# A change to a kernel

A Trainium2 kernel in raw Bass. Each change is traced through the code before it is run; then its result is given, and at the end why.

## The inputs

From the reference program:

~~~python
D_MODEL = 1024
BATCH = 1
SEQ = 256
DEPTH = 2
CTX_LEN = 256
GRID_W = 64
Q_BLOCK = 128
ROPE_THETA = 10000.0
EPS = 1e-6
F_GROUPS = 4
F_GROUP_DIM = 128
F_WIDTH = F_GROUPS * F_GROUP_DIM
MLA_HEADS = 8
MLA_Q_RANK = 256
MLA_KV_RANK = 256
MLA_NOPE_DIM = 64
MLA_ROPE_DIM = 32
MLA_QK_DIM = MLA_NOPE_DIM + MLA_ROPE_DIM
MLA_V_DIM = 64
MLA_WIDTH = MLA_HEADS * MLA_V_DIM
GQA_HEADS = 8
GQA_KV_HEADS = 2
GQA_GROUP = GQA_HEADS // GQA_KV_HEADS
GQA_HEAD_DIM = 64
GQA_WIDTH = GQA_HEADS * GQA_HEAD_DIM
GQA_KV_WIDTH = GQA_KV_HEADS * GQA_HEAD_DIM
N_BRANCHES = 3
D_FF = 4 * D_MODEL
N_MOD = 6
KV_COLS = MLA_KV_RANK + MLA_ROPE_DIM + 2 * GQA_KV_WIDTH
KV_SPLITS = (MLA_KV_RANK, MLA_KV_RANK + MLA_ROPE_DIM, MLA_KV_RANK + MLA_ROPE_DIM + GQA_KV_WIDTH)
REST_SPLITS = (F_WIDTH, F_WIDTH + MLA_Q_RANK, F_WIDTH + MLA_Q_RANK + GQA_WIDTH)
IN_COLS = KV_COLS + F_WIDTH + MLA_Q_RANK + GQA_WIDTH + N_BRANCHES * D_MODEL
D_FF_2 = 2816
NSA_HEADS = 8
NSA_GROUPS = 2
NSA_DH = 64
def setup_inputs(seed=0):
    out = dict(first_inputs(seed))
    for name, value in second_inputs(seed + 1).items():
        if name != "x":
            out[name + "_2"] = value
    return out
def setup_inputs(seed=0):
    import zlib
    import numpy as np
    out = dict(_drawn_inputs(seed))
    spreads = {}
    factors = {'ctx': 6.179,
     'b_ada': 4.541,
     'b_gate': 8.0,
     'mla_q_g': 8.0,
     'mla_kv_g': 8.0,
     'w_uq': 5.197,
     'w_uk': 5.846,
     'gqa_q_g': 8.0,
     'gqa_k_g': 8.0,
     'cmp_pos_k_2': 4.296,
     'gla_a_b_2': 2.969}
    for name, (base, spread) in spreads.items():
        noise = np.random.default_rng([zlib.crc32(name.encode()), seed]).standard_normal(out[name].shape)
        drawn = base * np.exp(spread * noise) if base else spread * noise
        out[name] = __import__('jax').numpy.asarray(drawn.astype(out[name].dtype))
    for name, factor in factors.items():
        out[name] = (out[name] * factor).astype(out[name].dtype)
    return out
~~~

## The kernel

This version passes the check below. Parts that the changes do not touch are left out, as marked.

~~~python
from contextlib import ExitStack, contextmanager
import concourse.bass as bass
from concourse import mybir
F32 = mybir.dt.float32
F32R = mybir.dt.float32r
ALU = mybir.AluOpType
ACT = mybir.ActivationFunctionType
AX = mybir.AxisListType.X
P = 128
D = 1024
KD = D // P
CTX, SEQ = 256, 256
TOK = CTX + SEQ
# ... lines 14 to 18 left out
HEADS, NOPE, ROPE, HD = 8, 64, 32, 64
# ... lines 20 to 28 left out
GH, DV, CHUNK = 4, 256, 64
# ... lines 30 to 34 left out
ADA_FIRST = 8
# ... lines 36 to 63 left out
def shape_constants():
# ... lines 65 to 69 left out
    c["pair"] = (i[:, None] // HD == i[None, :] // HD).astype(np.float64)
    def rotation(n):
        r = np.zeros((P, P))
        for m in range(P):
            half = n // 2
            if m % n < half:
                r[m + half, m] = -1.0
            else:
                r[m - half, m] = 1.0
        return r
    c["rot32"], c["rot64"] = rotation(ROPE), rotation(HD)
# ... lines 81 to 88 left out
    rows = np.repeat(np.arange(SEQ // grid_w), grid_w).astype(np.float32)
    cols = np.tile(np.arange(grid_w), SEQ // grid_w).astype(np.float32)
    for d_rot in (ROPE, HD):
        n = d_rot // 4
        freqs = np.float32(10000.0) ** (-np.arange(n, dtype=np.float32) / np.float32(n))
        a = np.concatenate([rows[:, None] * freqs, cols[:, None] * freqs], axis=-1).astype(np.float32)
# ... lines 95 to 100 left out
    c["eps64"] = np.full((P, 1), HD * EPS)
# ... lines 102 to 122 left out
            hot[k] = b == k
        return hot
    toeplitz = one_hot(255 - np.arange(512))
# ... lines 126 to 133 stand in the diff
        self.count = {}
        self.regs = []
        self.bank = 0
# ... lines 137 to 144 left out
    def next(self, name, n=1):
        self.count[name] = self.count.get(name, 0) + n
        return self.value(name)
    def take(self):
        b = self.bank
        self.bank = (b + 1) % BANKS
        return b, self.next(f"bank{b}")
    def again(self, b):
        return b, self.next(f"bank{b}")
    def last(self):
        b = (self.bank - 1) % BANKS
        return b, self.value(f"bank{b}")
    def panel(self):
        n = self.next("panel")
        assert self.kind() == "d"
# ... lines 160 to 162 left out
    def whole_panel(self):
        n = self.next("panel")
        assert self.kind() == "a"
        slot = (self.count["panel"] - 1) % SLOTS
        return slot, self.value("panel", SLOTS - 1, SLOTS), n
    def kind(self, ahead=0):
        j = self.count.get("panel", 0) - 1 + ahead
        return RING[j] if j < PANELS_1 else "d"
# ... lines 171 to 181 left out
        before = dict(self.count)
# ... lines 183 to 190 left out
class Chip:
    def __init__(self, nc, ctx):
# ... lines 193 to 211 left out
        at = 2 * KD * SEQ
# ... lines 213 to 232 left out
        self.ps = ctx.enter_context(nc.psum_tensor("ps", [P, BANKS, 512], F32))
# ... lines 234 to 237 left out
        self.bank_done = [sem(f"bank_done{b}") for b in range(BANKS)]
        self.bank_read = [sem(f"bank_read{b}") for b in range(BANKS)]
        self.sem = {name: sem(name) for name in (
# ... lines 241 to 244 left out
            "mods_ready", "squared_qk", "normed", "latent_rounded", "rstd_ready", "roped", "row_max", "prob_ready",
# ... lines 246 to 251 left out
    def area(self, at, *dims, rounded=False):
        n = 1
        for d in dims:
            n *= d
        v = (self.arena_r if rounded else self.arena)[:, at:at + n]
        if len(dims) == 1:
            return v
        names = "abcd"[:len(dims)]
        return v.rearrange(f"p ({' '.join(names)}) -> p {' '.join(names)}", **dict(zip(names[1:], dims[1:])))
    def split(self, hi, lo, *dims):
        return self.area(hi, *dims, rounded=True), self.area(lo, *dims, rounded=True)
    def moved(self, result):
        return self.bank_read[result[0]], result[1]
    def col(self, name):
        at, n = CONST[name]
        return self.const[:, at:at + n]
    def vec(self, name, j):
        t, r, _ = VEC[name]
# ... lines 270 to 279 left out
def cut(v, *at):
    return v[0][at], v[1][at]
ALL = slice(None)
# ... lines 283 to 289 stand in the diff
SQ, MEAN, STD, PLAIN = 0, 4096, 4608, 5120
HID, HID_HI, HID_SLOTS = 0, 4 * KD * TOK, 4
A2, A2_HI, SILU2, PLAIN2, SQ2, STD2 = 0, 5632, 11264, 12288, 16400, 18448
# ... lines 293 to 300 left out
XN, VN, TABLE, HOT, HOTC, BIAS_ROW = 0, 4096, 9216, 9344, 9856, VM
BIAS_TAKE = 14
SH1, SC1, G1, SH2, SC2, G2 = (KD * j for j in range(6))
HALVES = [(0, CTX), (CTX, TOK)]
N_VEC = len(VEC) + 2
PER_BANK = {f"bank{b}": 31 for b in range(BANKS)}
PER_LAYER = {**PER_BANK, "panel": PANELS_2, "squared": 3 * KD, "h_ready": 4 * KD, "act2_split": FT, "small_in": 48, "blocks_split": 2,
             "cmp_prob": 1, "nsa_prob": HEADS, "ob_squared": KD, "oa_split": 1, "ob_split": 2, "merged": 4}
# ... lines 309 to 326 stand in the diff
        S, ps, area = k.sem, k.ps, k.area
        ident, ones, pair = k.col("ident"), k.col("ones"), k.col("pair")
        block = ctx.enter_context(nc.Block())
        kr, kg = area(KR, TOK), area(KG, TOK)
        vg, fin = area(VG, 4, P), area(FIN, 4, TOK)
# ... lines 332 to 338 stand in the diff
        ckv_split, cq_split = k.split(CKV_HI, CKV_LO, 2, TOK), k.split(CQ_HI, CQ_LO, 2, TOK)
        rstd_kv, rstd_cq = k.rstd[:, 0:4], k.rstd[:, 4:8]
# ... lines 341 to 346 left out
        branch_split = [k.split(hi, lo, 4, TOK) for hi, lo in ((FIN_HI, FIN), (OM_HI, OM), (OG_HI, OG))]
# ... lines 348 to 352 left out
        kcmp, vcmp, hidk = area(KCMP, NCMP), area(VCMP, 2, HD), area(HIDK, 2, 2 * NCMP)
# ... lines 354 to 361 left out
        at = CONST["cos32"][0]
# ... lines 363 to 365 left out
        at = CONST["pair"][0]
# ... lines 367 to 378 left out
        def modulated(sc, sh, halves):
            return lambda kt: [(slice(*HALVES[s]), k.mods[:, sc + kt, s:s + 1], k.mods[:, sh + kt, s:s + 1])
# ... lines 381 to 392 left out
        def _(sp):
# ... lines 394 to 399 left out
            def load(s, parts):
                for j, (dst, src) in enumerate(parts):
# ... lines 402 to 404 left out
            def at(s, off, rows, cols):
                return k.ring[s][:, off:off + rows * cols].rearrange("p (k n) -> p k n", k=rows)
            def rows(w, r0=0, n=None):
# ... lines 408 to 421 left out
            for name, (t, r, n) in VEC.items():
# ... lines 423 to 425 left out
                if name in ("gqa_q_g", "gqa_k_g"):
                    for half in range(2):
                        sp.dma_start(vn[r:r + n, t, half * HD:(half + 1) * HD], src).then_inc(S["vec_in"], 16)
# ... lines 429 to 438 left out
            def modulations(first, n):
                for j in range(first, first + n):
                    ada(j // (MODS // 2), j % (MODS // 2) * 256)
            def project(l):
                w_in = rows(W["w_in"][l:l + 1])
# ... lines 444 to 457 left out
                for c in (0, 2):
                    s = slot()
                    v = at(s, 0, KD, 256)
                    load(s, [(v[:, :, j * P + a * HD:j * P + a * HD + HD],
                              w_in[:, :, 1312 + (4 * a + c + j) * HD:1312 + (4 * a + c + j + 1) * HD])
# ... lines 463 to 465 left out
                load(s, [(at(s, 0, 2, 512), rows(W["w_uk"][l:l + 1])), (at(s, 1024, 2, 512), rows(W["w_uv"][l:l + 1]))])
# ... lines 467 to 470 left out
                load(s, [(at(s, 1536, 2, 256), rows(W["w_uk"][l:l + 1])[:, :, 0:256])] + [(uqn[:, t], uq[:, t, :, 0:NOPE]) for t in range(2)]
# ... lines 472 to 479 left out
            def mix_and_mlp(l):
                lay = slice(l, l + 1)
                w_in = rows(W["w_in"][lay])
                go = W["w_go"][lay].rearrange("o (a c d) n -> a d (o c) n", a=2, d=HD)
# ... lines 484 to 488 left out
                def out_of(name, n):
                    s = slot()
                    v = at(s, 0, 4, 512)
                    load(s, [(v[HD * a:HD * a + HD], go[a][:, :, n:n + 512]) for a in range(2)]
                         if name == "w_go" else [(v, rows(W[name][lay])[:, :, n:n + 512])])
# ... lines 494 to 503 stand in the diff
                        out_of(name, n)
                for j in range(4):
                    s = slot()
                    load(s, [(at(s, 0, KD, 256), rows(W["w_o"][lay])[:, :, 256 * j:256 * j + 256])])
                feature_rows("ln1", l)
                with sp.Fori(0, 4) as i, T.loop(i, 4, {"panel": 4}):
                    for j in range(4):
                        s = slot()
                        load(s, [(at(s, 0, KD, 256), rows(W["w1"][lay])[:, :, bass.ds(i * 1024 + j * 256, 256)])])
                with sp.Fori(0, 4) as i, T.loop(i, 4, {"panel": 4}):
                    for j in range(4):
                        s = slot()
                        load(s, [(at(s, 0, 2, D), rows(W["w2"][lay])[:, bass.ds(i * 8 + 2 * j, 2), :])])
                feature_rows("ln2", l)
            def ffn(l, f):
                lay = bass.ds(l, 1)
                gate, up, down = (rows(W[f"{f}_w_{x}_2"][lay]) for x in ("gate", "up", "down"))
# ... lines 521 to 531 left out
            def second_mixer(l):
                lay = bass.ds(l, 1)
                w_in = rows(W["w_in_2"][lay])
# ... lines 535 to 538 left out
                for c in (0, 2):
                    s = slot()
                    v = at(s, 0, KD, 256)
                    load(s, [(v[:, :, j * P + a * HD:j * P + a * HD + HD],
                              w_in[:, :, (4 * a + c + j) * HD:(4 * a + c + j + 1) * HD])
                             for j in range(2) for a in range(2)])
                for g in (0, 2):
                    s = slot()
                    v = at(s, 0, KD, 256)
                    load(s, [(v[:, :, j * P + r * HD:j * P + r * HD + HD],
                              w_in[:, :, 512 + (g + j) * HD:512 + (g + j + 1) * HD]) for j in range(2) for r in range(2)])
# ... lines 550 to 553 left out
                for x in range(2):
                    sp.dma_start(w_cmp[x], rows(W[f"cmp_{'kv'[x]}_w2_2"][lay])).then_inc(S["small_in"], 16)
                for j in range(4):
                    cols(1304 + 256 * j, 256)
                    s = slot()
                    load(s, [(at(s, 0, 8, 256), rows(W[f"cmp_{'kv'[j // 2]}_w1_2"][lay])[:, 8 * (j % 2):8 * (j % 2) + 8, :])])
# ... lines 560 to 563 left out
                nsa = W["w_branch_nsa_2"][lay].rearrange("o (a c d) n -> a d (o c) n", a=2, d=HD)
                for n in (0, 512):
                    s = slot()
                    v = at(s, 0, 4, 512)
                    load(s, [(v[HD * a:HD * a + HD], nsa[a][:, :, n:n + 512]) for a in range(2)])
                cols(4392 + D + 768, 256)
                for name in ("w_branch_gla_2", "w_out_2"):
                    for j in range(4):
                        s = slot()
                        load(s, [(at(s, 0, KD, 256), rows(W[name][lay])[:, :, 256 * j:256 * j + 256])])
            for j in range(SLOTS, ADA_FIRST):
# ... lines 575 to 593 left out
        def _(pe):
            T = Tally()
            def bank():
                b, n = T.take()
                if not (isinstance(n, int) and n == 1):
                    pe.wait_ge(k.bank_read[b], n - 1)
                return b
# ... lines 601 to 608 left out
            def products(o, pairs, start=True, stop=True):
                passes = []
                for a, b in pairs:
                    passes += [(a[0], b[0]), (a[0], b[1]), (a[1], b[0])] if isinstance(a, tuple) else [(a, b)]
                for j, (lhsT, rhs) in enumerate(passes):
                    mm = pe.matmul(o, lhsT, rhs, start=start and j == 0, stop=stop and j == len(passes) - 1,
                                   skip_group_check=True)
                    if fresh[0]:
                        mm.then_inc(k.panel_begun, 1)
                        fresh[0] = False
                return mm
# ... lines 620 to 644 left out
            def flip(o, src):
                return pe.transpose(o, src, ident)
# ... lines 647 to 716 left out
            def coefficients(cols, sums, scratch, tiles):
# ... lines 718 to 731 left out
                turned = T.last()
# ... lines 733 to 743 left out
                pe.wait_ge(*k.moved(turned))
# ... lines 745 to 780 left out
            def modulate():
                before, ada["rows"] = ada["rows"], modulation()
                if before:
                    mods_turned(before, ada["group"] - 1)
                ada["group"] += 1
            def modulated_last():
                mods_turned(ada["rows"], ada["group"] - 1)
                ada["rows"] = None
# ... lines 789 to 823 left out
            def sums(cols):
# ... lines 825 to 829 left out
                for t in range(4):
                    at = slice(t * P, t * P + P)
                    mm = products(ps[:, b, t:t + 1], [(sq_ckv[:, j, at], ones[:, 0:1]) for j in range(2)])
                    if at.start >= cols.start:
                        products(ps[:, b, 4 + t:5 + t], [(sq_cq[:, j, at], ones[:, 0:1]) for j in range(2)])
                        for c in range(4):
                            o = 8 + 8 * t + 2 * c
                            mm = products(ps[:, b, o:o + 2], [(sq_qg[:, c, at], pair[:, 0:P:HD])])
# ... lines 838 to 860 left out
            def attention(l, cols):
                todo = units(l)
                n = cols.stop - cols.start
                pv = first = None
                turned = {}
                def dense(tiles):
                    w = view(panel(), 0, KD, 256)
# ... lines 868 to 876 stand in the diff
                        c0 = HALVES[half][0] + q * P
                        qs = slice(c0, c0 + P)
                        bs = [bank() for _ in range(2)]
                        for a in range(2):
                            at = slice(HD * a, HD * a + HD)
                            x, y = (qn[at, c, qs], kn[at, c, keys]) if kind == "m" else (qg[at, c, qs], kg[at, keys])
                            mm = products(ps[:, bs[a], 0:keys.stop], [(x, y)], stop=kind == "g")
                            if kind == "g":
                                mm.then_inc(k.bank_done[bs[a]], 1)
                        if kind == "m":
                            for a in range(2):
                                r0 = HD * a + ROPE * (c % 2)
# ... lines 889 to 911 stand in the diff
                        pe.wait_ge(*k.moved(first))
                        result(SEQ, [(dft1[:, t, 0:P], cos_s[:, t, :]) for t in range(2)]
                               + [(dft1[:, t, P:2 * P], nsin_s[:, t, :]) for t in range(2)])
                        first = None
                    if u in dft_steps(l):
                        half, g = dft_steps(l)[u]
# ... lines 918 to 920 left out
                        for t in range(2):
                            c0 = HALVES[half][0] + t * P
                            mm = products(ps[:, b, t * 2 * P:(t + 1) * 2 * P], [(fin[:, g, c0:c0 + P], dft_d)])
                        mm.then_inc(k.bank_done[b], 1)
                        first = T.last()
                    if u in OPENED[l]:
                        dense(2)
                    if u in FOURIER[l]:
                        w = view(panel(), 0, 4, 512)
                        if u == min(FOURIER[l]):
# ... lines 931 to 945 stand in the diff
                    for g in range(1, 3):
                        for j in range(2):
# ... lines 948 to 981 left out
            def mlp(l, cols, behind):
# ... lines 983 to 1010 left out
                for m in range(KD):
                    for j in range(2):
# ... lines 1013 to 1016 left out
                        elif m == KD - 1:
# ... lines 1018 to 1124 left out
            def in_projections():
# ... lines 1126 to 1168 left out
                turned = T.last()
# ... lines 1170 to 1183 left out
                pe.wait_ge(*k.moved(turned))
# ... lines 1185 to 1194 left out
            def sparse_attention(compressed):
# ... lines 1196 to 1204 left out
                pv, turned = None, {}
                for u in range(HEADS + 2):
# ... lines 1207 to 1240 left out
                    if u >= 2:
                        c, q = (u - 2) // 2, u % 2
                        if q == 0:
                            pv = bank()
                        pe.wait_ge(*k.moved(turned[u - 2]))
# ... lines 1246 to 1256 left out
                        if q == 1:
                            mm.then_inc(k.bank_done[pv], 1)
            def linear_attention(keys_in):
# ... lines 1260 to 1273 left out
                for n in range(NCH - 1):
                    rows = slice(CHUNK * (n % 2), CHUNK * (n % 2) + CHUNK)
                    for hp in range(2):
                        b = bank()
                        for j in range(2):
                            h = 2 * hp + j
                            mm = products(ps[:, b, j * DV:j * DV + DV],
                                          [(kst[rows, n // 2, h, :], vb[rows, n // 2, h * DV:h * DV + DV])])
# ... lines 1282 to 1306 left out
            def merge():
# ... lines 1308 to 1313 left out
                for x_split, sem, tiles in ((ob_split, "ob_split", 4), (mixed2_split, "merged", 2)):
                    for j in range(4):
                        w = view(panel(), 0, KD, 256)
                        bs = [bank() for _ in range(2)]
                        if sem == "merged" and j == 3:
                            for m, b in enumerate(bs):
# ... lines 1320 to 1337 left out
            for kt in range(KD):
                pe.wait_ge(S["final_ready"], T.next("final_ready"))
                for t in range(2):
                    at = slice(t * P, t * P + P)
                    mm = flip(ps[:, bs[2 * (kt // 4) + t], kt % 4 * P:kt % 4 * P + P], plain2[:, kt, at])
# ... lines 1343 to 1349 left out
        def _(pool):
            T = Tally()
            def low():
                s, _, _ = T.panel()
                pool.wait_ge(k.hi_ready[s], T.split_rounds(s))
                for c0 in range(0, SLOT, SLOT // 4):
# ... lines 1356 to 1362 stand in the diff
                    low()
            rest = PANELS_1 + LAYERS * PANELS_2 - T.count["panel"]
# ... lines 1365 to 1369 left out
        def _(act):
            T = Tally()
            def skip(n):
                for _ in range(n):
                    T.take()
                return T.last()
            eps, one = k.col("eps"), k.col("one")
            def split():
                while T.kind(1) == "a":
                    T.whole_panel()
                s, rounds, _ = T.panel()
                act.wait_ge(k.panel_landed[s], rounds * LAND)
                act.activation(k.ring_hi[s][:, :], k.ring[s][:, :], ACT.Copy).then_inc(k.hi_ready[s], 1)
            act.wait_ge(*k.moved(skip(1)))
            act.wait_ge(S["silu_zero"], T.next("silu_zero"))
            for s, name in enumerate(("c_ctx", "c")):
# ... lines 1386 to 1389 left out
            def modulation(group):
                b, v = T.take()
                act.wait_ge(k.bank_done[b], v)
                act.activation(k.mod_rows[group % 2], ps[:, b, :], ACT.Copy).then_inc(k.bank_read[b], 1)
            def first_norm(centred, affine):
# ... lines 1395 to 1398 left out
                modulate()
# ... lines 1400 to 1402 left out
                modulate()
                skip(2)
                modulate()
                modulate()
                modulated_last()
# ... lines 1408 to 1411 left out
            def modulate_tokens(plain, cols, affine, last=None):
                for kt in range(KD):
# ... lines 1414 to 1422 left out
                    act.activation(k.h[0][:, kt, cols], plain[:, kt, cols], ACT.Copy).then_inc(S["h_rounded"], 1)
# ... lines 1424 to 1434 left out
            def coefficients(cols, sums, scratch, tiles):
# ... lines 1436 to 1439 left out
                act.activation(scratch.strips[:, 0:n], ps[:, b, 0:n], ACT.Copy).then_inc(k.bank_read[b], 1)
                skip(1)
                turned = T.take()
# ... lines 1443 to 1452 left out
                act.activation(k.token_rows[0:nr, 0:n], ps[0:nr, b, 0:n], ACT.Copy).then_inc(k.bank_read[b], 1)
                b, v = ends
                act.wait_ge(k.bank_done[b], v)
                act.activation(token_ends[0:33, 0:n], ps[0:33, b, 0:n], ACT.Copy).then_inc(k.bank_read[b], 1)
# ... lines 1457 to 1461 left out
            def modulate():
                modulation(ada["group"])
                ada["group"] += 1
                if ada["turn"]:
                    skip(1)
                ada["turn"] = True
            def modulated_last():
                skip(1)
                ada["turn"] = False
            def project(l, cols, behind=None):
# ... lines 1472 to 1490 left out
                for x, (b, v) in zip((kr, kg), tiles[2:4]):
# ... lines 1492 to 1494 left out
                    act.activation(x, ps[:, b, 0:TOK], ACT.Copy).then_inc(k.bank_read[b], 1)
# ... lines 1496 to 1511 left out
                act.activation(vg, ps[:, b, :].rearrange("p (t c) -> p t c", t=4),
                               ACT.Copy).then_inc(k.bank_read[b], 1)
                b, v = T.take()
                act.wait_ge(k.bank_done[b], v)
                act.activation(fin[:, 0, cols], ps[:, b, 0:n], ACT.Copy).then_inc(k.bank_read[b], 1)
            def sums(cols):
                for o, w in ((std_kv, RANK), (std_kg, HD)):
# ... lines 1519 to 1528 left out
            def heads(cols):
# ... lines 1530 to 1533 left out
                for t in range(4):
                    b, v = T.take()
                    act.wait_ge(k.bank_done[b], v)
                    act.activation(vm[:, t, :], ps[:, b, 0:512], ACT.Identity, scale=rstd_kv[:, t:t + 1]).then_inc(k.bank_read[b], 1)
                split()
                for o in [qn[:, c, cols] for c in range(4)] + [qr[:, j, cols] for j in range(2)]:
                    b, v = T.take()
                    act.wait_ge(k.bank_done[b], v)
                    act.activation(o, ps[:, b, 0:n], ACT.Copy).then_inc(k.bank_read[b], 1)
                skip(len(rotated))
            def attention(l, cols):
                todo = units(l)
# ... lines 1546 to 1548 left out
                def fin_tiles(ms):
                    for m in ms:
                        b, v = T.take()
# ... lines 1552 to 1560 stand in the diff
                        n = HALVES[half][1]
                        tt = 2 * half + q
                        tiles = [T.take() for _ in range(2)]
# ... lines 1564 to 1579 stand in the diff
                    if second is not None:
                        half, g = second
                        b, v = T.take()
                        act.wait_ge(k.bank_done[b], v)
                        act.activation(fin[:, g, slice(*HALVES[half])], ps[:, b, 0:SEQ],
                                       ACT.Copy).then_inc(k.bank_read[b], 1)
# ... lines 1586 to 1590 left out
                    if u in OPENED[l]:
# ... lines 1592 to 1599 left out
                    if 0 <= u - ROUND[l] < 4:
                        g = u - ROUND[l]
                        act.activation(branch_split[0][0][:, g, cols], fin[:, g, cols], ACT.Copy) \
# ... lines 1603 to 1616 stand in the diff
                act.wait_ge(*k.moved(attended))
                for x, x_split in zip(branch[1:], branch_split[1:]):
                    act.activation(x_split[0][:, :, cols], x[:, :, cols], ACT.Copy).then_inc(S["branch_rounded"], 1)
# ... lines 1620 to 1635 left out
            def mixed_half(c, cols):
                act.wait_ge(S["gated"], T.next("gated", 4))
                for j in range(2 * c, 2 * c + 2):
                    two = slice(2 * j, 2 * j + 2)
                    act.activation(mixed_split[0][:, two, cols], mixed[:, two, cols], ACT.Copy) \
# ... lines 1641 to 1657 left out
            def mlp(l, cols, behind):
# ... lines 1659 to 1681 left out
                def rounded(kt):
                    act.activation(hid_hi[:, kt % HID_SLOTS, :], hid[:, kt, :], ACT.Copy).then_inc(S["hid_rounded"], 1)
# ... lines 1684 to 1748 left out
            def ffn(panels_after):
                def pair(j, two, first=False):
# ... lines 1751 to 1760 left out
                    act.activation(act2_split[0][:, two, :], act2[:, two, :], ACT.Copy).then_inc(S["act2_rounded"], 1)
# ... lines 1762 to 1769 left out
            def in_projections():
# ... lines 1771 to 1774 left out
                for kt in range(KD):
                    act.wait_ge(S["h_plain"], T.next("h_plain"))
                    act.activation(k.h2[0][:, kt, :], plain2[:, kt, :], ACT.Copy).then_inc(S["h_rounded"], 1)
# ... lines 1778 to 1785 left out
                act.activation(area(ALR, SEQ)[0:16, :], ps[0:16, b, 0:SEQ], ACT.Copy).then_inc(k.bank_read[b], 1)
# ... lines 1787 to 1791 left out
                for key, value in ((kslc, vslc), (kwin, vwin)):
# ... lines 1793 to 1795 left out
                    act.activation(key, ps[:, b, 0:SEQ], ACT.Copy).then_inc(k.bank_read[b], 1)
                    b, v = T.take()
                    act.wait_ge(k.bank_done[b], v)
                    act.activation(value, two(b), ACT.Copy).then_inc(k.bank_read[b], 1)
                act.wait_ge(S["minus_abs_z"], T.next("minus_abs_z"))
                act.activation(t1, t1, ACT.Exp).then_inc(S["act_step"], 1)
# ... lines 1802 to 1809 left out
                act.activation(kin, t1, ACT.Exp, scale=-1.0 / TAU).then_inc(S["edecay"], 1)
# ... lines 1811 to 1814 left out
                act.activation(tail, tail, ACT.Exp, scale=1.0 / TAU).then_inc(S["edecay"], 1)
# ... lines 1816 to 1827 left out
                def values(c):
# ... lines 1829 to 1831 left out
                    act.activation(vb[:, :, c * 256:c * 256 + 256], ps[:, b, :].rearrange("p (t c) -> p t c", t=2),
                                   ACT.Copy).then_inc(k.bank_read[b], 1)
# ... lines 1834 to 1846 left out
                act.activation(vcmp, ps[:, b, HD:3 * HD].rearrange("p (g c) -> p g c", g=2),
                               ACT.Copy).then_inc(k.bank_read[b], 1)
                values(2)
                values(3)
            def plain_tiles(dst):
                for o in dst:
                    b, v = T.take()
                    act.wait_ge(k.bank_done[b], v)
                    act.activation(o, ps[:, b, 0:SEQ], ACT.Copy).then_inc(k.bank_read[b], 1)
# ... lines 1856 to 1861 left out
            def sparse_attention():
# ... lines 1863 to 1865 left out
                act.activation(pc, pc, ACT.Exp).then_inc(S["cmp_exp"], 1)
                for u in range(HEADS + 2):
# ... lines 1868 to 1881 left out
                    if 1 <= u <= HEADS:
                        q = (u - 1) % 2
                        n = 2 * (q + 1)
                        for a in range(2):
                            b, v = T.take()
                            act.wait_ge(k.bank_done[b], v)
                            act.activation(probT2[q][:, a], ps[:, b, 0:n * P].rearrange("p (t c) -> p t c", t=n),
                                           ACT.Copy).then_inc(k.bank_read[b], 1)
                    if u == 2:
                        b, v = T.take()
                        act.wait_ge(k.bank_done[b], v)
                        act.activation(pcT, ps[:, b, :].rearrange("p (t c) -> p t c", t=4),
                                       ACT.Copy).then_inc(k.bank_read[b], 1)
                    if u >= 2 and u % 2 == 0:
                        attended = skip(1)
                return attended
            def linear_attention(attended):
                for t in range(2):
                    b, v = T.take()
                    act.wait_ge(k.bank_done[b], v)
                    act.activation(kst[:, t], ps[:, b, :].rearrange("p (t c) -> p t c", t=4),
                                   ACT.Copy).then_inc(k.bank_read[b], 1)
# ... lines 1904 to 1910 left out
                act.wait_ge(*k.moved(attended))
                act.activation(oa_split[0], oa, ACT.Copy).then_inc(S["oa_rounded"], 1)
# ... lines 1913 to 1923 left out
            def merge(l):
# ... lines 1925 to 1927 left out
                for hp in range(2):
                    four = slice(4 * hp, 4 * hp + 4)
                    act.wait_ge(S["ob_ready"], T.next("ob_ready"))
                    act.activation(ob_split[0][:, four, :], ob[:, four, :], ACT.Copy).then_inc(S["ob_rounded"], 1)
                sigmoid_tiles(6)
                for j in range(4):
# ... lines 1934 to 1937 left out
                    act.activation(mixed2_split[0][:, two, :], gate1[:, two, :], ACT.Copy).then_inc(S["merged_rounded"], 1)
# ... lines 1939 to 1960 left out
        def _(dve):
            T = Tally()
            def skip(n):
                for _ in range(n):
                    T.take()
                return T.last()
# ... lines 1967 to 1994 left out
            def modulate(rows=True):
                if rows:
                    skip(1)
                if ada["turn"]:
                    ada["done"].append((ada["group"] - 1, *T.take()))
                ada["turn"] = rows
                ada["group"] += rows
            def modulations():
                for group, b, v in ada["done"]:
                    modulation(group, b, v)
                ada["done"] = []
# ... lines 2006 to 2173 left out
            def sums(l):
                kv, kg_sum, rows = (T.take() for _ in range(3))
                dve.wait_ge(*k.moved(kv))
                dve.reciprocal(std_kv, std_kv)
                dve.wait_ge(*k.moved(rows))
# ... lines 2179 to 2189 left out
            def rope():
                todo = rotated
                for j, (name, x) in enumerate(todo):
# ... lines 2193 to 2195 left out
                    dve.tensor_tensor(area(ROT + j * SEQ, SEQ), ps[:, b, 0:SEQ], sin, ALU.mult) \
# ... lines 2197 to 2200 left out
                for j, (name, x) in enumerate(todo):
                    ins = dve.tensor_tensor(x[:, CTX:TOK], x[:, CTX:TOK], area(ROT + j * SEQ, SEQ), ALU.add)
                ins.then_inc(S["roped"], 1)
            def attention(l, cols):
                todo = units(l)
                n_cols = cols.stop - cols.start
                score, opened = {}, []
                out_of = None
                second = False
                def moved(u):
                    kind, half, c, q = todo[u]
                    b, n = out_of
                    dve.wait_ge(k.bank_done[b], n)
                    o = om if kind == "m" else og
                    dve.tensor_copy(o[:, c, slice(*HALVES[half])], ps[:, b, 0:SEQ]).then_inc(k.bank_read[b], 1)
                def maxima(u):
                    kind, half, c, q = todo[u]
                    buf, n, tt = u % 2, HALVES[half][1], 2 * half + q
                    nmax = k.stat[:, 8 * buf:8 * buf + 2]
                    score[u] = [T.take() for _ in range(2)]
                    for a, (b, v) in enumerate(score[u]):
# ... lines 2222 to 2225 left out
                    rstd = over(rstd_cq[:, tt:tt + 1], [P, 2]) if kind == "m" else rstd_qg[:, tt, c, :]
                    dve.tensor_tensor(nmax, nmax, rstd, ALU.mult).then_inc(S["row_max"], 1)
                def probabilities(u):
                    buf, n = u % 2, HALVES[todo[u][1]][1]
                    dve.wait_ge(*k.moved(score[u][1]))
                    rsum = k.stat[:, 8 * buf + 2:8 * buf + 4]
# ... lines 2232 to 2255 stand in the diff
                    if second:
                        skip(1)
                        second = False
# ... lines 2259 to 2263 left out
                    if u in OPENED[l]:
# ... lines 2265 to 2271 left out
                    if u in FOURIER[l]:
                        for m in range(4):
                            m += 4 * (u == FOURIER[l][1])
                            dve.wait_ge(*k.moved(opened[m]))
                            b, v = T.take()
# ... lines 2277 to 2284 stand in the diff
                if l == 0:
                    x = k.xT[:, :, cols]
                    dve.tensor_scalar(x, x, ALPHA, None, ALU.mult)
# ... lines 2288 to 2315 left out
            def residual(tile, b, cols, halves, g):
                for s in halves:
                    c0, c1 = HALVES[s]
# ... lines 2319 to 2553 left out
            def sparse_attention():
# ... lines 2555 to 2581 left out
                out_of = {}
                def moved(u):
                    b, n = out_of[u // 2]
                    dve.wait_ge(k.bank_done[b], n)
                    return dve.tensor_copy(oa[:, u // 2, :], ps[:, b, 0:SEQ]).then_inc(k.bank_read[b], 1)
# ... lines 2587 to 2739 left out
~~~

## The check

Each version is built for the chip and then run in the instruction-level simulator with its race detector on. The run must end, and the outputs must be finite and agree with the reference within bounds. A version can fail by a data race, a semaphore race, a deadlock, NaN or inf, wrong values, a read of memory that it has not written, or a refusal by the build. The simulator fills memory that was never written with NaN and refuses most reads of bytes that still belong to an earlier tile.

## Change 1, to the kernel above

~~~diff
--- before.py
+++ after.py
@@ -126,8 +126,8 @@
     blocks = one_hot(s[None, :] - (np.arange(NCMP)[:, None] * CMP_STRIDE + CMP_BLOCK - 1))
     return {"consts": consts, "minus_ones": -np.ones((1, D), np.float32), "bucket_of_distance": toeplitz,
             "bucket_of_block": np.ascontiguousarray(blocks.reshape(BUCKETS + 1, NCMP * SEQ))}
-RING = "a" * ADA_FIRST + "d" * 10 + "a" * 16 + "dddd" + "a" * 8 + "d" + "a" * 4 + "d" * 49 \
-    + "d" * 10 + "a" * 8 + "dddd" + "aadaa" + "d" * 49
+RING = "a" * ADA_FIRST + "d" * 10 + "a" * 16 + "dddd" + "a" * 12 + "d" * 50 \
+    + "d" * 10 + "a" * 8 + "dddd" + "a" * 4 + "d" * 50
 assert len(RING) == PANELS_1 and RING.count("a") == ADA
 class Tally:
     def __init__(self):
@@ -283,7 +283,7 @@
 ARENA = 19456
 CKV_HI, CKV_LO, CQ_HI, CQ_LO, VG, KG, QG, DFT1, KR, QR, QN, KN, FIN, OM, VM = (
     0, 1024, 2048, 3072, 4096, 4608, 5120, 7168, 7680, 8192, 9216, 11264, 13312, 15360, 17408)
-PROB, PROBT, ROT, OG = 0, 3072, 0, VM
+PROB, PROBT, ROT, OG = 0, 2048, 0, VM
 SQ_CKV, SQ_CQ, SQ_QG, SQ_KG, STD_KV, STD_KG = OM, OM + 1024, VM, FIN + 1536, FIN + 512, FIN + 1024
 FIN_HI, OM_HI, OG_HI, MIXED, TMP_M, GATES = DFT1, 0, 2048, QN, VG, FIN
 MIXED_HI = 0
@@ -309,18 +309,17 @@
 def units(l):
     return [(kind, half, c, q) for kind in "mg" for half in ((0, 1) if l == 0 else (1,)) for c in range(HEADS // 2)
             for q in range(2)]
-LAG_T, LAG_PV = 2, 3
-GROUPS = (1, 3, 4, 6, 8, 10, 12, 13, 20, 21, 23, 25, 29, 31), (1, 2, 4, 6, 11, 13)
+LAG = 2
+GROUPS, LAST = ((1, 2, 4, 6, 8, 10, 11, 12, 19, 20, 22, 24, 26, 28), (1, 2, 4, 6, 11, 13)), (30, 14)
 OPENED = (15, 16, 17, 18), (7, 8, 9, 10)
-FOURIER = (26, 32), (12, 16)
+FOURIER = (32, 33), (16, 17)
 ROUND = 16, 8
-AHEAD = (13, 14, 15, 16, 24, 30, 31, 32), (5, 7, 8, 9, 10, 13, 15, 16)
+AHEAD = (13, 14, 15, 16, 28, 30, 32, 33), (5, 7, 8, 9, 13, 15, 16, 17)
 def dft_steps(l):
     todo = [(half, g) for half in ((0, 1) if l == 0 else (1,)) for g in range(4)]
-    first = 4 if l == 0 else 2
-    return {first + j: u for j, u in enumerate(todo)}
+    return {2 + j: u for j, u in enumerate(todo)}
 def pv_opens(u, todo):
-    return u >= LAG_PV and todo[u - LAG_PV][3] == 0
+    return LAG <= u < len(todo) + LAG and todo[u - LAG][3] == 0
 def build(nc, W, out, scratch, copies):
     with ExitStack() as ctx:
         k = Chip(nc, ctx)
@@ -332,7 +331,7 @@
         qg, qn, qr = area(QG, 4, TOK), area(QN, 4, TOK), area(QR, 2, TOK)
         kn, vm = area(KN, 4, TOK), area(VM, 4, TOK)
         om, og = area(OM, 4, TOK), area(OG, 4, TOK)
-        prob, probT = area(PROB, 3, 2, TOK), area(PROBT, 4, SEQ)
+        prob, probT = area(PROB, 2, 2, TOK), area(PROBT, 4, SEQ)
         dft1 = area(DFT1, 2, 2 * P)
         sq_ckv, sq_cq, sq_qg, sq_kg = area(SQ_CKV, 2, TOK), area(SQ_CQ, 2, TOK), area(SQ_QG, 4, TOK), area(SQ_KG, TOK)
         std_kv, std_kg = area(STD_KV, TOK), area(STD_KG, TOK)
@@ -494,10 +493,9 @@
                 modulations(*((8, 16) if l == 0 else (36, 8)))
                 for n in (0, 512):
                     gates(0, n)
-                modulations(*((24, 8) if l == 0 else (44, 2)))
-                out_of("w_fo", 0)
-                modulations(*((32, 4) if l == 0 else (46, 2)))
-                out_of("w_fo", 512)
+                modulations(*((24, 12) if l == 0 else (44, 4)))
+                for n in (0, 512):
+                    out_of("w_fo", n)
                 for n in (0, 512):
                     for g, name in ((1, "w_mo"), (2, "w_go")):
                         gates(g, n)
@@ -868,9 +866,16 @@
                     return two_results(n, [tile(w, m, k.h, cols) for m in range(tiles)])
                 dense(2)
                 pe.wait_ge(S["roped"], T.next("roped"))
-                for u in range(len(todo) + LAG_PV):
-                    if u == len(todo) + LAG_PV - 1:
-                        modulated_last()
+                for u in range(len(todo) + LAG):
+                    if LAG <= u < len(todo) + LAG:
+                        _, half, _, _ = todo[u - LAG]
+                        pe.wait_ge(S["prob_ready"], T.next("prob_ready"))
+                        for a in range(2):
+                            b = bank()
+                            for t in range(HALVES[half][1] // P):
+                                mm = flip(ps[:, b, t * P:t * P + P], prob[:, (u - LAG) % 2, a, t * P:t * P + P])
+                            mm.then_inc(k.bank_done[b], 1)
+                        turned[u - LAG] = T.last()
                     if u < len(todo):
                         kind, half, c, q = todo[u]
                         keys = slice(0, HALVES[half][1])
@@ -889,23 +894,10 @@
                                 rot = slice(r0, r0 + ROPE)
                                 products(ps[:, bs[a], 0:keys.stop], [(qr[rot, (2 * c + a) // 4, qs], kr[rot, keys])],
                                          start=False).then_inc(k.bank_done[bs[a]], 1)
-                    if u >= LAG_PV:
-                        kind, half, c, q = todo[u - LAG_PV]
-                        tt = HALVES[half][1] // P
-                        if pv_opens(u, todo):
-                            pv = bank()
-                        pe.wait_ge(*k.moved(turned[u - LAG_PV]))
-                        for t in range(tt):
-                            for a in range(2):
-                                at = slice(HD * a, HD * a + HD)
-                                h = 2 * c + a
-                                mm = products(ps[at, pv, q * P:q * P + P],
-                                              [(vm[:, t, h * HD:h * HD + HD] if kind == "m" else vg[:, t, at],
-                                                probT[:, t, a * P:a * P + P])], t == 0, t == tt - 1)
-                        if q == 1:
-                            mm.then_inc(k.bank_done[pv], 1)
                     if u in GROUPS[l]:
                         modulate()
+                    if u == LAST[l]:
+                        modulated_last()
                     if u == 0:
                         fin_in = dense(1)
                     if first:
@@ -931,15 +923,21 @@
                             pe.wait_ge(S["branch_split"], T.next("branch_split", 4))
                         for m in (0, 2):
                             two_results(n, [tile(w, m + j, branch_split[0], cols) for j in range(2)])
-                    if LAG_T <= u < len(todo) + LAG_T:
-                        _, half, _, _ = todo[u - LAG_T]
-                        pe.wait_ge(S["prob_ready"], T.next("prob_ready"))
-                        for a in range(2):
-                            b = bank()
-                            for t in range(HALVES[half][1] // P):
-                                mm = flip(ps[:, b, t * P:t * P + P], prob[:, (u - LAG_T) % 3, a, t * P:t * P + P])
-                            mm.then_inc(k.bank_done[b], 1)
-                        turned[u - LAG_T] = T.last()
+                    if u >= LAG:
+                        kind, half, c, q = todo[u - LAG]
+                        tt = HALVES[half][1] // P
+                        if pv_opens(u, todo):
+                            pv = bank()
+                        pe.wait_ge(*k.moved(turned[u - LAG]))
+                        for t in range(tt):
+                            for a in range(2):
+                                at = slice(HD * a, HD * a + HD)
+                                h = 2 * c + a
+                                mm = products(ps[at, pv, q * P:q * P + P],
+                                              [(vm[:, t, h * HD:h * HD + HD] if kind == "m" else vg[:, t, at],
+                                                probT[:, t, a * P:a * P + P])], t == 0, t == tt - 1)
+                        if q == 1:
+                            mm.then_inc(k.bank_done[pv], 1)
             def branches(l, cols):
                 n = cols.stop - cols.start
                 for c in range(2):
@@ -1356,7 +1354,7 @@
                     part = slice(c0, c0 + SLOT // 4)
                     ins = pool.tensor_tensor(k.ring_lo[s][:, part], k.ring[s][:, part], k.ring_hi[s][:, part], ALU.subtract)
                 ins.then_inc(k.lo_ready[s], 1)
-            for kind in RING[:RING.rindex("a") + 2]:
+            for kind in RING[:RING.rindex("a") + 3]:
                 if kind == "a":
                     T.whole_panel()
                 else:
@@ -1552,9 +1550,15 @@
                         act.wait_ge(k.bank_done[b], v)
                         act.activation(fin[:, m, cols], ps[:, b, 0:n_cols], ACT.Copy).then_inc(k.bank_read[b], 1)
                 fin_tiles((1, 2))
-                for u in range(len(todo) + LAG_PV):
-                    if u == len(todo) + LAG_PV - 1:
-                        modulated_last()
+                for u in range(len(todo) + LAG):
+                    if LAG <= u < len(todo) + LAG:
+                        tt = HALVES[todo[u - LAG][1]][1] // P
+                        for a in range(2):
+                            b, v = T.take()
+                            act.wait_ge(k.bank_done[b], v)
+                            act.activation(probT[:, 0:tt, a * P:a * P + P],
+                                           ps[:, b, 0:tt * P].rearrange("p (t c) -> p t c", t=tt),
+                                           ACT.Copy).then_inc(k.bank_read[b], 1)
                     if u < len(todo):
                         kind, half, c, q = todo[u]
                         buf = u % 2
@@ -1564,16 +1568,16 @@
                         act.wait_ge(S["row_max"], T.next("row_max"))
                         for a, (b, v) in enumerate(tiles):
                             act.wait_ge(k.bank_done[b], v)
-                            act.activation(prob[:, u % 3, a, 0:n], ps[:, b, 0:n], ACT.Exp,
+                            act.activation(prob[:, buf, a, 0:n], ps[:, b, 0:n], ACT.Exp,
                                            bias=k.stat[:, 8 * buf + a:8 * buf + a + 1],
                                            scale=rstd_cq[:, tt:tt + 1] if kind == "m" else rstd_qg[:, tt, c, a:a + 1],
                                            accum_out=k.stat[:, 8 * buf + 2 + a:8 * buf + 3 + a]) \
                                 .then_inc(k.bank_read[b], 1)
-                    if pv_opens(u, todo):
-                        attended = skip(1)
                     if u in GROUPS[l]:
                         modulate()
-                    if u in AHEAD[l]:
+                    if u == LAST[l]:
+                        modulated_last()
+                    if u in AHEAD[l] and u in OPENED[l]:
                         split()
                     if u == 0:
                         fin_tiles((3,))
@@ -1603,14 +1607,10 @@
                             .then_inc(S["branch_rounded"], 1)
                     if u in FOURIER[l]:
                         skip(4)
-                    if LAG_T <= u < len(todo) + LAG_T:
-                        tt = HALVES[todo[u - LAG_T][1]][1] // P
-                        for a in range(2):
-                            b, v = T.take()
-                            act.wait_ge(k.bank_done[b], v)
-                            act.activation(probT[:, 0:tt, a * P:a * P + P],
-                                           ps[:, b, 0:tt * P].rearrange("p (t c) -> p t c", t=tt),
-                                           ACT.Copy).then_inc(k.bank_read[b], 1)
+                    if u in AHEAD[l] and u not in OPENED[l]:
+                        split()
+                    if pv_opens(u, todo):
+                        attended = skip(1)
                 return attended
             def branches(l, cols, attended):
                 n = cols.stop - cols.start
@@ -2232,24 +2232,23 @@
                     dve.reciprocal(rsum, rsum).then_inc(S["dve_step"], 1)
                     dve.wait_ge(S["dve_step"], T.next("dve_step"))
                     for a in range(2):
-                        p = prob[:, u % 3, a, 0:n]
+                        p = prob[:, u % 2, a, 0:n]
                         ins = dve.tensor_scalar(p, p, rsum[:, a:a + 1], None, ALU.mult)
                     ins.then_inc(S["prob_ready"], 1)
                 skip(2)
-                for u in range(len(todo) + LAG_PV):
-                    if u == len(todo) + LAG_PV - 1:
-                        modulate(rows=False)
-                        modulations()
+                for u in range(len(todo) + LAG):
+                    if LAG <= u:
+                        skip(2)
                     if u < len(todo):
                         maxima(u)
-                    if pv_opens(u, todo):
-                        out_of = T.take()
-                    elif u >= LAG_PV:
-                        moved(u - LAG_PV)
+                    if u >= 4 and u % 2 == 0:
+                        moved(u - 3)
                     if 1 <= u <= len(todo):
                         probabilities(u - 1)
                     if u in GROUPS[l]:
                         modulate()
+                    if u == LAST[l]:
+                        modulate(rows=False)
                     modulations()
                     if u == 0:
                         skip(1)
@@ -2277,8 +2276,9 @@
                             dve.wait_ge(k.bank_done[b], v)
                             dve.tensor_tensor(mixed[:, m, cols], mixed[:, m, cols], ps[:, b, 0:n_cols], ALU.mult) \
                                 .then_inc(k.bank_read[b], 1)
-                    if LAG_T <= u < len(todo) + LAG_T:
-                        skip(2)
+                    if pv_opens(u, todo):
+                        out_of = T.take()
+                moved(len(todo) - 1)
                 scales((l * MODS + SC2,) + ((MODS + SC1,) if l == 0 else ()))
             def branches(l, cols):
                 n = cols.stop - cols.start
~~~

### Trace

1. What each hunk alters.
- `RING`: panel kinds move so that the two `w_fo` panels follow all "a" panels.
- `PROBT` goes from 3072 to 2048, and `prob` from 3 to 2 buffers.
- `LAG = 2` replaces `LAG_T`/`LAG_PV`. `GROUPS`, `LAST`, `FOURIER`, `AHEAD`, `dft_steps` and `pv_opens` change.
- SP: modulations and `w_fo` loads are reordered.
- PE: transposes of u-2 move to the front of a step and PV of u-2 to the end, so the PSUM bank order changes.
- Pool: `rindex("a") + 3`.
- ACT: the same order in takes, `prob[:, buf]`, and splits in two places.
- DVE: `skip(2)` first, `moved(u - 3)` on even u after `maxima(u)`, `out_of` taken last.

2. Panels. Old first layer: "a" 8+16+8+4 = 36 and "d" 10+4+1+49 = 64. New: 8+16+12 = 36 and 10+4+50 = 64. Second layer: "a" 8+4 = 12 and "d" 64, both before and after. SP loads `(24, 12)` and then two `w_fo` panels, which is "a"*12 then "d". For l = 1 it loads `(44, 4)` and then two. Pool's slice now ends two "d" past the last "a", again covering both `w_fo` panels. `GROUPS` keeps 14 and 6 entries, `AHEAD` 8 and 8. The counts agree.

3. Does `prob` with two buffers fit below `PROBT`? 2*2*512 = 2048 elements starting at 0, so `PROBT` = 2048 begins where it ends. `probT` is 4*256 = 1024, ending at 3072. No overlap between them.

4. Can ACT's exp of u overwrite `prob[u % 2]` while PE still transposes u-2? ACT at step u first does `act.wait_ge(k.bank_done[b], v)` for both transpose banks of u-2. Both increments come from the last flip of each bank, so the reads are finished. DVE's scaling of u-2 precedes them through `prob_ready`. Closed.

5. Can ACT overwrite `probT` while PV of u-3 reads it? PV of u-3 is issued at the end of step u-1, before the flips of step u. The Trainium skill (TensorE page) states that matmuls complete in program order, so `bank_done` of those flips covers PV's reads. Closed by that wait.

6. Do the three tallies agree on bank order in a step? PE: flips 2, scores 2, `modulate`, `modulated_last`, dense at u = 0, first result, DFT, opened, Fourier, PV. ACT takes 2, takes 2, then modulate, last, `fin_tiles((3,))`, second, the DFT's `skip(1)`, opened, `skip(4)`, `skip(1)`. DVE: `skip(2)`, two in `maxima`, modulate, rows=False, `skip(1)`, the rest, and `out_of = T.take()`. The printed parts agree.

7. Does every `bank()` wait have a release that can run first? PE's `bank()` does `pe.wait_ge(k.bank_read[b], n - 1)`, with banks rotating by `(b + 1) % BANKS`. `ps` is `[P, BANKS, 512]` in F32, one 2 KiB bank per index. The value of `BANKS` is left out, but PSUM has 8 banks per partition (PSUM page of the Trainium skill), so `BANKS` is at most 8.

8. The PV bank, first trip. At u = 2 PE opens `pv` last, as take number p. It holds units 0 and 1. Its `bank_done` increment comes with q == 1, at the end of u = 3. Its only reader is DVE's `moved(1)`, at u = 4, written after `maxima(u)`:
`maxima(u)` / `if u >= 4 and u % 2 == 0:` / `moved(u - 3)`.

9. PE's takes after p. At u = 3: flips of unit 1 take p+1 and p+2, scores of unit 3 take p+3 and p+4. `dft_steps` starts at 2, so u = 3 may add the result of the first DFT stage and a new stage, up to p+6. At u = 4: flips of unit 2, then scores of unit 4. Even with no extra takes the flips are p+5 and p+6 and the scores p+7 and p+8. With the two DFT takes, p+8 falls on the second flip bank. Either way, p+8 is the bank of `pv` again, at or before `bs = [bank() for _ in range(2)]` of unit 4.

10. What does p+8 wait for? It needs `bank_read[pv]` to count the copy in `moved(1)`. DVE reaches that only after `maxima(4)`, which takes the two score banks of unit 4 and reduces them into `nmax`. The wait lines inside `maxima` are left out. A maximum over the scores cannot be ordered without their `bank_done`, though, and every printed reader of a PE bank waits on it. Both `bank()` calls precede any score matmul of unit 4, so neither score is issued. PE waits for DVE and DVE waits for PE.

11. Could another line release the bank? ACT only does `attended = skip(1)` for PV. The other DVE `moved` call stands after the loop. In a wait on the previous use, `n == 1` is exempt, but p+8 is at least the second use. Nothing releases it.

12. How did the earlier order compare? PV opened after the scores of an odd step u. Until `moved`, PE took that step's extras, 2 flips, and 2 scores of u+1: 4 plus extras. At u = 5 a DFT pair makes 6, still short of 8. The new order needs 2+2+2+2 plus extras, which is 8 at the least. The added pair of flips between opening and `moved` explains the difference.

13. A middle trip: pv opens at u = 20 and `moved(19)` at u = 22. u = 21 takes 4 and u = 22 takes 4 before DVE can finish `maxima(22)`. The same cycle would recur, but the first one blocks. The last trip closes by the call after the loop: `moved(len(todo) - 1)` follows PV of unit 31 at u = 33 without a `maxima`.

14. Weighing. Buffers, panel counts and tallies close. The bank cycle at u = 4 of the first attention is independent of timing, so it is met on every schedule. The forecast is a deadlock: PE on `bank_read` of the PV bank, DVE on `bank_done` of unit 4's scores, with ACT starved behind them.

Verdict before the run: it deadlocks (chance of passing: 5 in 100).

### Result

The version deadlocked.

~~~text
DeadlockException: Deadlock detected!
simulate(): machine quiescent with 30 timeline(s) still parked — deadlock:
  core 0 I-14177: parked on SemWait { wait: SyncWait { sync_type: semaphore, id: 106, ant_name: Some("hi_ready2"), wait_mode: sem_ge_imm, wait_value: Some(3), wait_reg: None }, receive_overhead_ns: 35 }
  core 0 I-14753: parked on SemWait { wait: SyncWait { sync_type: semaphore, id: 114, ant_name: Some("bank_done1"), wait_mode: sem_ge_imm, wait_value: Some(11), wait_reg: None }, receive_overhead_ns: 8 }
[cut]
~~~

## Trying a fix

Step 10 found it: `maxima(4)` stands before `moved(1)`. Likely `bank_done1` at 11 (I-14753) is ACT's wait on an unissued flip bank, while `hi_ready2` at 3 (I-14177) is Pool's `low` awaiting a later ACT split. The message is cut. The PV copy must precede `maxima(u)`.

~~~diff
--- before.py
+++ after.py
@@ -2240,8 +2240,8 @@
                     if LAG <= u:
                         skip(2)
+                    if u >= 4 and u % 2 == 0:
+                        moved(u - 3)
                     if u < len(todo):
                         maxima(u)
-                    if u >= 4 and u % 2 == 0:
-                        moved(u - 3)
                     if 1 <= u <= len(todo):
                         probabilities(u - 1)
~~~

`moved(u - 3)` needs only the PV products that end PE's step u-1, and it takes no bank, so the tallies stay equal. An odd step takes 2 flips, 2 scores and at most 2 extras, or 2 flips and 4 Fourier banks, so six takes never wrap onto the open bank. The last copy still follows the loop. The left-out panel lines and the later splits could hide a second fault, which keeps some doubt. Chance of passing: 83 in 100.

The patched version passed the check.

The run confirms that the bank cycle is gone and shows no second fault in this check; the patched version was not run on a chip. The patch cures the fault: the copy no longer stands behind a reduction whose scores need its bank. It adds no wait and takes no bank. That six takes do not wrap onto the open bank needs `BANKS` to be at least 7, and its value is left out of the print. What it gives up is the issue order `maxima(u)` first: that reduction now queues behind PV's wait. The likely reading of `bank_done1` stays a guess.

## Why change 1 failed

The rule comes from the code's own waits: a rotating bank must be released by work that depends on nothing PE issues after that bank's next take. Earlier, `pv` opened after an odd step's scores, so at most six takes, extras included, came between its opening and the end of the next step's scores, although `maxima` stood before `moved` there too. On a chip the same waits are unsatisfiable, which the Trainium skill's page on hangs lists as a cause.

The trace in hindsight. The forecast was right, by the right cause. Steps 8 to 10 decided it. Recounted, p+8 is the second flip bank with the DFT takes and the second score bank without them; step 13's 4 + 4 takes also hold. One sentence is false: step 12 ends by laying the difference on an added pair of flips, but 4 against 8 is four takes, a pair of flips and a pair of scores, since `pv` now stays open over the flips and scores of two steps. Step 7 rested on the unprinted `BANKS`, bounded by 8, and step 10 on the left-out waits in `maxima`; the pass of the patched version, which only moves `moved` forward, bears out the cycle that the two lead to, not the value of `BANKS`. No second fault was named, and the closed doubts about `prob`, `probT` and panel counts are consistent with that pass.

To carry over. When a reordering opens a rotating PSUM bank earlier or adds takes before its evacuation, count the takes from opening to release, and check that the releasing copy does not stand behind a wait on work issued after the bank's next use.
